# A change to a kernel

A Trainium2 kernel in raw Bass. Each change is traced through the code before it is run; then its result is given, and at the end why.

## The inputs

From the reference program:

~~~python
D_MODEL = 1024
BATCH = 1
SEQ = 512
DEPTH = 1
DSA_PATTERNS = ((128, 1), (512, 4), (2048, 16))
DSA_GROUPS = 3
DSA_HEADS = 8
DSA_HEAD_DIM = 64
DSA_WIDTH = DSA_HEADS * DSA_HEAD_DIM
DSA_BLOCK = 128
ROPE_THETA = 10000.0
GDN_HEADS = 8
GDN_KEY_DIM = 64
GDN_VAL_DIM = 64
GDN_K_WIDTH = GDN_HEADS * GDN_KEY_DIM
GDN_V_WIDTH = GDN_HEADS * GDN_VAL_DIM
GDN_CONV = 4
GDN_CHUNK = 64
NORM_EPS = 1e-6
IN_SIZES = (
    DSA_GROUPS * 3 * DSA_WIDTH,
    DSA_WIDTH,
    2 * GDN_K_WIDTH + GDN_V_WIDTH,
    GDN_V_WIDTH,
    GDN_HEADS,
    GDN_HEADS,
    D_MODEL,
    D_MODEL,
)
IN_WIDTH = sum(IN_SIZES)
GRID_W = 64
CTX_LEN = 256
HEAD_DIM = D_MODEL // 16
A_HEADS = 4
B_HEADS = 4
C_HEADS = 8
A_WIDTH = A_HEADS * HEAD_DIM
B_WIDTH = B_HEADS * HEAD_DIM
C_WIDTH = C_HEADS * HEAD_DIM
MIX_WIDTH = A_WIDTH + B_WIDTH + C_WIDTH
HGRN_CHUNK = 16
HGRN_F_FLOOR = 1e-20
RWKV_W_RANK = 64
RWKV_A_RANK = 64
RWKV_G_RANK = 128
RWKV_LN_EPS = 64e-5
NA_WIN_ROWS = 8
NA_WIN_COLS = 16
def setup_inputs(seed=0):
    out = dict(first_inputs(seed))
    for name, value in second_inputs(seed + 1).items():
        if name != "x":
            out[name + "_2"] = value
    return out
def setup_inputs(seed=0):
    import zlib
    import numpy as np
    out = dict(_drawn_inputs(seed))
    spreads = {}
    factors = {'gdn_norm_w': 3.034,
     'ctx_2': 13.748,
     'norm1_gain_2': 8.0,
     'norm2_gain_2': 37.808,
     'b_ada_2': 2.973,
     'hgrn_gn_gain_2': 64.0,
     'rwkv_w_up_2': 30.384,
     'rwkv_a0_2': 8.0,
     'rwkv_kk_scale_2': 200.0,
     'rwkv_k_a_2': 8.0,
     'rwkv_ln_gain_2': 200.0,
     'rwkv_ln_bias_2': 200.0,
     'na_q_gain_2': 64.0,
     'na_k_gain_2': 64.0,
     'na_rpb_2': 200.0,
     'b_router_group_2': 64.0,
     'b_router_expert_2': 64.0,
     'c_ctx_2': 6.438,
     'rwkv_w0_2': 8.0}
    for name, (base, spread) in spreads.items():
        noise = np.random.default_rng([zlib.crc32(name.encode()), seed]).standard_normal(out[name].shape)
        drawn = base * np.exp(spread * noise) if base else spread * noise
        out[name] = jnp.asarray(drawn.astype(out[name].dtype))
    for name, factor in factors.items():
        out[name] = (out[name] * factor).astype(out[name].dtype)
    return out
~~~

## The kernel

This version passes the check below. Parts that the changes do not touch are left out, as marked.

~~~python
import math
from contextlib import ExitStack
import numpy as np
import concourse.bass as bass
from concourse import mybir
F32 = mybir.dt.float32
ALU = mybir.AluOpType
ACT = mybir.ActivationFunctionType
AX = mybir.AxisListType
P = 128
S = 512
CTX = 256
# ... lines 13 to 18 left out
HD = 64
# ... lines 20 to 34 left out
        self.eng, self.sem, self.n = eng, sem, 0
# ... lines 36 to 54 left out
        s.sem = dict(zip(names, self.handles))
# ... lines 56 to 64 left out
class Program:
    def __init__(self, sems, **engines):
        self.sems, self.engines = list(sems), engines
def in_turn(*parts, over=None, start=0.0):
    total = over or start + sum(share for share, prog in parts)
    spans, at = [], start
# ... lines 71 to 90 left out
def follow(*parts):
    total = sum(share for share, prog in parts)
    spans, at = [], 0.0
# ... lines 94 to 108 left out
        self.ring, self.tiles, self.at = ring, tiles, 0
# ... lines 110 to 126 left out
        at, i, g = min(waiting)
        waiting.remove((at, i, g))
        after = next(g, None)
# ... lines 130 to 157 left out
def projection(nc, K, h, tiles, banks, emptied=None, early=0, ready=None):
    n, first, ws = len(tiles), K.stream.take(len(tiles)), K.stream
    def place(t, out):
        bank, at, width = out[0], out[1], out[2]
# ... lines 162 to 205 left out
def feature_tile(to, ctx=True):
# ... lines 207 to 226 left out
        for i, (to, of) in enumerate(pieces):
# ... lines 228 to 231 left out
        for to, of in ((cos, consts["cos1"]), (sin, consts["sin1"])):
# ... lines 233 to 235 left out
        for to, of in late:
# ... lines 237 to 252 left out
        nc.scalar.activation(rate, rate, ACT.Exp, scale=-0.5).then_inc(sem["rooted"], 1)
# ... lines 254 to 281 left out
    nc.scalar.activation(rstd, rstd, ACT.Exp, scale=-0.5).then_inc(sem["rooted"], 1)
# ... lines 283 to 303 left out
        link = Chain(eng, sem["v"])
# ... lines 305 to 318 left out
        nc.scalar.activation(r1, r1, ACT.Exp, scale=-0.5).then_inc(sem["rooted"], 1)
        eng.wait_ge(sem["scaled"], 1)
        nc.scalar.activation(r12, r12, ACT.Ln, scale=1.0 / D, bias=K.eps).then_inc(sem["rooted"], 1)
        eng.wait_ge(sem["rooted"], 3)
        nc.scalar.activation(r12, r12, ACT.Exp, scale=-0.5).then_inc(sem["rooted"], 1)
# ... lines 324 to 327 left out
        link = Chain(eng, sem["v"])
# ... lines 329 to 342 left out
def last_norm(nc, K, x, hm, h_tok, gain, shift, wr, br, lg_t, lg, count1, loads, weights):
# ... lines 344 to 349 left out
        for to, of in loads:
# ... lines 351 to 379 left out
    def vector(eng, sem):
        yield 0.0
        def scale(k):
# ... lines 383 to 436 left out
def values(nc, K, h, v, z, banks):
    ws, parts, groups = K.stream, KD // 2, 3
# ... lines 439 to 480 left out
def rope(nc, K, tiles, n, cos, sin, banks, regrouped):
    nb, nt = len(banks), len(tiles)
    same = lambda x: x
# ... lines 484 to 490 left out
    def vector(eng, sem):
        for t, x in enumerate(tiles):
            yield (t + 0.5) / nt
            eng.wait_ge(sem["rotated"], t + 1)
            own, of_tables = (grouped, by_column) if t < regrouped else (same, same)
# ... lines 496 to 501 left out
def attention(nc, K, items, ready, s_sb, pt_sb, stat, take, sbanks, tbanks, mbank):
# ... lines 503 to 505 left out
    at = 4 * nseg
# ... lines 507 to 511 left out
    flat = [ch for group in chunks_of for ch in group]
# ... lines 513 to 515 left out
    steps = n_pairs + 2
# ... lines 517 to 569 left out
    def vector(eng, sem):
        link = Chain(eng, sem["v"])
# ... lines 572 to 587 left out
        def invert(p):
            eng.wait_ge(sem["exped"], 2 * p + 2)
            if p >= 2:
                eng.wait_ge(sem["mixed"], p - 1)
            nc.vector.reciprocal(inv[:, p % 2], den[:, p % 2]).then_inc(sem["inverse"], 1)
# ... lines 593 to 647 left out
        sem = st.sem
# ... lines 649 to 744 left out
def dilated_join(nc, K, z, order, far, stat, far_stat, gated, banks):
    low, den = stat[:, 0], stat[:, 1]
    cols = lambda x: x.rearrange("p t h -> p (t h)")
    def tensor(eng, sem):
        yield 0.0
        for t in range(TT):
            rows = slice(32 * t, 32 * t + 32)
# ... lines 752 to 767 left out
            ins.then_inc(sem["spread"], 1)
# ... lines 769 to 772 left out
    def vector(eng, sem):
        link = Chain(eng, sem["v"])
# ... lines 775 to 778 left out
        near, both = cols(low[:, 0]), cols(low[:, 1])
        link(nc.vector.tensor_tensor(both, near, cols(far_stat[:, 0]), ALU.min))
        nc.vector.tensor_tensor(near, both, near, ALU.subtract)
        nc.vector.tensor_tensor(both, both, cols(far_stat[:, 0]), ALU.subtract).then_inc(sem["diffed"], 1)
# ... lines 783 to 789 left out
        nc.vector.tensor_tensor(both, both, cols(den[:, 0]), ALU.mult).then_inc(sem["weighed"], 1)
        natural = lambda x: x.rearrange("p a i -> p i a")
        for m in range(4):
            yield 0.48 + 0.14 * m
            eng.wait_ge(sem["spread"], m + 1)
# ... lines 795 to 804 left out
    def sb(name, shape, stack=top):
        return stack.enter_context(nc.sbuf_tensor(name, shape, F32))
    h = sb("h1", [P, KD, S])
    K.gdn_gain = sb("gdn_gain", [P, S])
    held = ExitStack()
    def hold(name, shape):
        return held.enter_context(nc.sbuf_tensor(name, shape, F32, side="right"))
# ... lines 812 to 836 left out
        return nc.alloc_sbuf_tensor(name, shape, F32, side="right")
    K.vecs2, K.rows2, K.reset = sb("vecs2", [P, N_VECS2]), sb("rows2", [P, 768]), sb("reset", [P, T2])
    at = 0
# ... lines 840 to 843 left out
    K.cond, K.b_ada, K.norm1, K.norm2 = take(16), take(48), take(8), take(8)
    K.hlb, K.mu, K.rw, K.na_gain, K.desc, K.eps_ln = take(8), take(9), take(18), take(2), take(8), take(1)
    K.count, K.one_row = take(SLOTS), take(N_EXP)
    K.mod, K.gains = sb("mod", [P, 48, 2]), sb("gains", [P, 3, KD])
def second_inputs(nc, K):
    K.far, K.inputs = ExitStack(), ExitStack()
    K.nqkv = [K.far.enter_context(nc.sbuf_tensor(n, shape, F32, side="right"))
              for n, shape in (("n_q", [P, 4, S]), ("n_k", [P, 4, T2]), ("n_v", [P, NCH, 512]))]
    K.h2 = K.inputs.enter_context(nc.sbuf_tensor("h2", [P, KD, T2], F32, side="right"))
ADA_GROUPS, ADA_PARTS, ADA_SLOTS = 3, 4, 4
# ... lines 854 to 857 left out
        at = 0.0
# ... lines 859 to 887 left out
def merge_stage(nc, K, a, h, x1, gatedB, merged):
# ... lines 889 to 892 left out
    wide, out = sb("ada_cond", [P, KD, 32]), sb("ada_out", [P, 2, 512])
    n_parts, banks = ADA_GROUPS * ADA_PARTS, 6
    after = {}
    for part in range(n_parts):
# ... lines 897 to 901 left out
    with Stage(nc, "merge", "gated", "taken", "v", *[f"ada{j}" for j in range(ADA_SLOTS)],
               "vecs", "zero", "silud", "used", "copied", "turned", "modded") as st:
        sem = st.sem
# ... lines 905 to 961 left out
        def _(act):
            act.wait_ge(sem["vecs"], 64)
            act.wait_ge(sem["zero"], 1)
            nc.scalar.activation(wide[:, :, 0:2], K.cond.rearrange("p (k c) -> p k c", c=2), ACT.Silu).then_inc(sem["silud"], 1)
            for x in range(KD):
# ... lines 967 to 970 left out
                for i in range(2 * x, 2 * x + 2):
                    for part in after.get(i, ()):
                        if part % ADA_PARTS == ADA_PARTS - 1:
# ... lines 974 to 977 left out
                            nc.scalar.activation(out[:, g % 2], K.psum[:, banks], ACT.Copy).then_inc(sem["copied"], 1)
            act.preload_act_table_set(LOG_EXP)
        @st.block.vector
        def _(dve):
# ... lines 982 to 987 left out
            nc.vector.memset(wide[:], 0.0).then_inc(sem["zero"], 1)
# ... lines 989 to 1003 left out
def out_project(nc, K, src, x, gain, banks, sums, buffers):
# ... lines 1005 to 1040 left out
    def scalar(eng, sem):
        for t in range(KD):
            yield (t + 1.3) / KD
            eng.wait_ge(sem["taken"], t + 1)
            for i in range(2):
# ... lines 1046 to 1048 left out
                nc.scalar.activation(to, x[:, t], ACT.Square, scale=gain[:, t:t + 1] if i else 1.0).then_inc(sem["squared"], 1)
# ... lines 1050 to 1077 left out
def last_project(nc, K, a, wide, mix_r, x, gain, mixed):
    sums, acc = 7, K.rstd[:, 1]
    bank = lambda t: t if t < 5 else t - 5
    def sync(eng, sem):
        yield 0.0
        for t in range(KD):
            eng.dma_start(wide[:, t], a["wo2"][t][:, 2:4]).then_inc(sem["loaded"], 16)
    def tensor(eng, sem):
# ... lines 1086 to 1088 left out
        for t in range(KD):
            if t >= 5:
                eng.wait_ge(sem["taken"], t - 4)
            for k in range(2):
                if t == 0 and k == 1:
                    eng.wait_ge(mixed, 2)
                m = nc.tensor.matmul(K.psum[:, bank(t)], wide[:, t, k], mix_r[:, k], start=(k == 0), stop=(k == 1))
# ... lines 1096 to 1112 left out
    def scalar(eng, sem):
        yield 1.0
        for t in range(KD):
            eng.wait_ge(sem["taken"], t + 1)
            if t >= 3:
                eng.wait_ge(sem["added"], t - 2)
            nc.scalar.activation(acc if t == 0 else K.tmp[:, t % 2], x[:, t], ACT.Square).then_inc(sem["squared"], 1)
    return Program(["loaded", "done", "taken", "squared", "added"], sync=sync, tensor=tensor, vector=vector, scalar=scalar)
def over_heads(ap, n=HD):
    shape = list(ap.shape) + [n]
    return ap.unsqueeze(len(ap.shape)).broadcast_to(shape)
def over_rows(ap, n):
    return ap.unsqueeze(1).broadcast_to([ap.shape[0], n] + list(ap.shape[1:]))
# ... lines 1126 to 1132 stand in the diff
    eh, lh = slice(early, early + HD), slice(late, late + HD)
    halves = (slice(0, HD), slice(HD, P))
    upper = early > 0
    top = LEVELS - 1
# ... lines 1137 to 1147 stand in the diff
    def row(g, i):
        bank = K.psum[:, seed_banks[2 * g + i // per_bank]]
# ... lines 1150 to 1167 stand in the diff
            nc.gpsimd.tensor_tensor(btw[:, lane], at[:, b, :, 0], over_rows(mask, 4), ALU.mult).then_inc(sem["between"], 1)
    def tensor(eng, sem):
        def products(s):
            b, lv, lane = steps[s]
            eng.wait_ge(sem["ycopied"], s + 1)
            if s >= 2:
                eng.wait_ge(sem["updated"], s - 1)
            bank = K.psum[:, banks[2 + s % 2]].rearrange("p (x i n) -> p x i n", x=2, i=4)
            for i in range(4):
                if lv == top:
                    m = nc.tensor.matmul(bank[eh, 1, i], yw[lh, lane, i], xt[lh, b, i, lh], start=True, stop=True)
                    continue
                for h in halves:
                    if lv < top - 1 or h == eh:
                        m = nc.tensor.matmul(bank[h, 0, i], xw[h, lane, 1, i], yw[h, lane, i], start=True, stop=True)
                if lv < top - 1:
                    continue
# ... lines 1185 to 1198 stand in the diff
                eng.wait_ge(sem["begun"], b + 1)
            if s >= lanes:
                eng.wait_ge(sem["updated"], s - lanes + 1)
            if s >= 2:
                eng.wait_ge(sem["ycopied"], s - 1)
            bank = K.psum[:, banks[s % 2], :4 * HD].rearrange("p (i n) -> p i n", i=4)
            for i in range(4):
                if lv == top:
                    m = nc.tensor.matmul(bank[lh, i], at[eh, b, i, 1], xw[eh, lane, 0, i], start=True, stop=True)
                    continue
# ... lines 1209 to 1241 stand in the diff
        def begin(s):
            b, lv, lane = steps[s]
            if s >= lanes:
                eng.wait_ge(sem["y"], s - lanes + 1)
# ... lines 1246 to 1272 stand in the diff
            bank = K.psum[:, banks[2 + s % 2]].rearrange("p (x i n) -> p x i n", x=2, i=4)
            if lv == top:
                nc.vector.tensor_scalar(xt[eh, b, :, lh], bank[eh, 1], -1.0, None, ALU.mult).then_inc(sem["updated"], 1)
            elif lv == top - 1:
                nc.vector.tensor_tensor(xw[eh, lane, 0], xw[eh, lane, 0], bank[eh, 0], ALU.subtract)
                nc.vector.tensor_tensor(xt[eh, b, :, eh], xw[eh, lane, 1], bank[eh, 1], ALU.subtract)
                nc.vector.tensor_tensor(xt[lh, b, :, lh], xw[lh, lane, 1], bank[lh, 1], ALU.subtract).then_inc(sem["updated"], 1)
            else:
                flat = lambda x: x.rearrange("p i n -> p (i n)")
                link(nc.vector.tensor_tensor(xw[:, lane, 0], xw[:, lane, 0], bank[:, 0], ALU.subtract))
                nc.vector.transpose(flat(xw[:, lane, 1]), flat(xw[:, lane, 0])).then_inc(sem["updated"], 1)
# ... lines 1284 to 1290 stand in the diff
def inverse_buffers(sb, name, lanes):
    return sb(name + "b", [P, lanes, 4, HD]), sb(name + "x", [P, lanes, 2, 4, HD]), sb(name + "y", [P, lanes, 4, HD])
def head_norm(nc, K, x, nt, nh, gain, square, stat, bias=None, eps=None, ready=None):
    def scalar(eng, sem):
        eng.preload_act_table_set(LOG_EXP)
        for t in range(nt):
            yield 0.1 * t
            nc.scalar.activation(square[:, t], x[:, t], ACT.Square).then_inc(sem["squared"], 1)
        yield 0.5
        eng.wait_ge(sem["summed"], 1)
        nc.scalar.activation(stat, stat, ACT.Ln, scale=1.0 / HD, bias=K.eps if eps is None else eps).then_inc(sem["rooted"], 1)
        eng.wait_ge(sem["rooted"], 1)
        nc.scalar.activation(stat, stat, ACT.Exp, scale=-0.5).then_inc(sem["rooted"], 1)
    def vector(eng, sem):
        link = Chain(eng, sem["v"])
        yield 0.4
        eng.wait_ge(sem["squared"], nt)
        nc.vector.tensor_reduce(stat, square.rearrange("p t (h d) -> p (t h) d", d=HD), AX.X, ALU.add).then_inc(sem["summed"], 1)
# ... lines 1309 to 1320 left out
def head_norm_stage(nc, K, name, x, nt, nh, gain, square, stat, bias=None, eps=None):
    weave(nc, name, head_norm(nc, K, x, nt, nh, gain, square, stat, bias, eps))
def rms(nc, K, tiles, n, gains, mean, banks):
    nb, nt = len(banks), len(tiles)
    groups = [range(g, min(g + 4, nt)) for g in range(0, nt, 4)]
    root = lambda t: K.psum[:, banks[t % nb], :n(t)]
    def scalar(eng, sem):
        for group in groups:
# ... lines 1329 to 1333 left out
            for t in group:
                yield (group[0] + 2.5) / nt
                eng.wait_ge(sem["summed"], t + 1)
                nc.scalar.activation(root(t), root(t), ACT.Ln, scale=mean, bias=K.eps).then_inc(sem["logged"], 1)
            for t in group:
                eng.wait_ge(sem["logged"], t + 1)
                nc.scalar.activation(root(t), root(t), ACT.Exp, scale=-0.5).then_inc(sem["rooted"], 1)
# ... lines 1341 to 1353 left out
def l2(nc, K, tiles, n, gains, floor, banks):
    nb, nt = len(banks), len(tiles)
    def scalar(eng, sem):
        for t, x in enumerate(tiles):
# ... lines 1358 to 1366 left out
            nc.scalar.activation(r, r, ACT.Exp, scale=-0.5).then_inc(sem["rooted"], 1)
# ... lines 1368 to 1386 left out
def gdn_logs(nc, K, ba, g, beta, g_scr):
    x, y = g_scr[:, 0].rearrange("p (t h) -> p t h", h=8), g_scr[:, 1].rearrange("p (t h) -> p t h", h=8)
    def vector(eng, sem):
        link = Chain(eng, sem["v"])
        yield 0.0
        link(nc.vector.tensor_tensor(x, ba[:, :, 8:16], over_rows(K.dt_bias, TT), ALU.add))
        nc.vector.tensor_tensor(y, ba[:, :, 8:16], over_rows(K.dt_bias, TT), ALU.add).then_inc(sem["x0"], 1)
# ... lines 1394 to 1400 left out
    def scalar(eng, sem):
# ... lines 1402 to 1406 left out
        nc.scalar.activation(y, y, ACT.Exp, scale=-1.0).then_inc(sem["e"], 1)
# ... lines 1408 to 1412 left out
def gdn_rows(nc, K, g, beta, g_scr, Gt, wide, qkv, q_e, kb_e, row_e, banks):
    bank_of = lambda i: banks[1 + i % 3]
    def gpsimd(eng, sem):
        yield 0.0
        nc.gpsimd.tensor_copy(wide[:, 0], over_heads(g[:].rearrange("p t h -> p (t h)"))).then_inc(sem["wide"], 1)
        nc.gpsimd.tensor_copy(wide[:, 1], over_heads(beta[:].rearrange("p t h -> p (t h)"))).then_inc(sem["wide"], 1)
    def tensor(eng, sem):
        yield 0.2
        eng.wait_ge(sem["wide"], 2)
# ... lines 1422 to 1424 left out
        for i in range(8):
# ... lines 1426 to 1433 left out
            ins.then_inc(sem[("rows", "betas")[which]], 1)
    def scalar(eng, sem):
        for m in range(4):
            yield 0.33 + 0.16 * m
            eng.wait_ge(sem["rows"], m + 1)
# ... lines 1439 to 1441 left out
    def vector(eng, sem):
        link = Chain(eng, sem["v"])
# ... lines 1444 to 1446 left out
        nc.vector.tensor_tensor(g_scr[:, 0], K.psum[:, banks[0], 32:64], Gt[:], ALU.subtract).then_inc(sem["less"], 1)
# ... lines 1448 to 1453 left out
    return Program(["wide", "sums", "rows", "betas", "exped", "keyed", "less", "v"], gpsimd=gpsimd, tensor=tensor, scalar=scalar, vector=vector)
def gdn_products(nc, K, g, Gt, qkv, kb_e, at, attn, dec, dec2, banks):
# ... lines 1456 to 1506 left out
    def gpsimd(eng, sem):
        for b in range(n):
# ... lines 1509 to 1513 left out
            nc.gpsimd.tensor_tensor(dec2[:, b % 2, 1], dec[:, b % 2], over_rows(K.upto, 4), ALU.mult).then_inc(sem["masked"], 1)
# ... lines 1515 to 1520 left out
    return Program([], vector=vector)
def gdn_scan(nc, K, xt, attn, q_e, kb_e, row_e, k_decay, v_beta, state, zz, vn, upd, o, banks):
    def tensor(eng, sem):
        for c in range(TT):
# ... lines 1525 to 1535 left out
            for hh in range(8):
                ins = nc.tensor.matmul(K.psum[:, banks[1], hh * HD:(hh + 1) * HD], xt[:, 2 * c + hh % 2, hh // 2], zz[:, hh * HD:(hh + 1) * HD], start=True, stop=True)
# ... lines 1538 to 1548 left out
    def vector(eng, sem):
        link = Chain(eng, sem["v"])
        yield 0.0
        nc.vector.memset(state[:], 0.0).then_inc(sem["state"], 1)
        for c in range(TT):
            yield (c + 0.2) / TT
            eng.wait_ge(sem["ks"], c + 1)
            nc.vector.tensor_tensor(zz[:], v_beta[:, c], K.psum[:, banks[0]], ALU.subtract).then_inc(sem["z"], 1)
            yield (c + 0.75) / TT
            eng.wait_ge(sem["kv"], c + 1)
            link(nc.vector.tensor_tensor(upd[:], K.psum[:, banks[3]].rearrange("p (m n) -> p m n", m=4), over_rows(K.head_ones, 4), ALU.mult))
# ... lines 1560 to 1563 left out
    def scalar(eng, sem):
        for c in range(TT):
# ... lines 1566 to 1569 left out
            nc.scalar.activation(vn[:], K.psum[:, banks[1]], ACT.Copy).then_inc(sem["vcopied"], 1)
            yield (c + 0.9) / TT
            eng.wait_ge(sem["out"], c + 1)
            nc.scalar.activation(o[:, c], K.psum[:, banks[2]], ACT.Copy).then_inc(sem["ocopied"], 1)
    return Program(["ks", "z", "vn", "vcopied", "kv", "out", "state", "v", "ocopied"], tensor=tensor, vector=vector, scalar=scalar)
def gdn_inputs(nc, K, a, h, ba, beta, w_ba, bank, rep):
# ... lines 1576 to 1588 left out
    def scalar(eng, sem):
        yield 1.0
        eng.wait_ge(sem["done"], 1)
        nc.scalar.activation(ba[:].rearrange("p t n -> p (t n)"), K.psum[:, bank, 0:64], ACT.Copy)
        nc.scalar.activation(beta[:], K.psum[:, bank, 0:64].rearrange("p (t n) -> p t n", n=16)[:, :, 0:8], ACT.Sigmoid)
    return Program(["loaded", "rep", "done"], sync=sync, tensor=tensor, scalar=scalar)
def gated_delta(nc, K, a, h, x1, join, held, gatedA, gatedB, merged):
    ph = ExitStack()
    def sb(name, shape, stack=ph):
# ... lines 1598 to 1601 left out
    part = lambda lo, size, how, **kw: pool[:, lo:lo + size].rearrange(how, **kw)
    qkv, dec = part(0, 6144, "p (t n) -> p t n", n=S), part(6144, 1024, "p (s i n) -> p s i n", s=2, i=4)
    dec2 = part(7168, 2048, "p (s w i n) -> p s w i n", s=2, w=2, i=4)
    xt, work = part(0, 4096, "p (b i n) -> p b i n", b=8, i=4), (part(4096, 1024, "p (l i n) -> p l i n", l=4, i=4),
# ... lines 1606 to 1609 left out
    small = pool[:, 8192:8192 + 3 * 32 * SEED].rearrange("p (x n c) -> p x n c", x=3, c=SEED)
    seeds = Seeds(sb("g_rep", [P, SEED, P]), small[:, 0], small[:, 1], small[:, 2])
    with ExitStack() as p2:
        x_c = sb("g_xc", [P, 2, S + 3], p2)
        weave(nc, "gp", conv(nc, K, h, x_c, qkv, range(4)), in_turn((27, join), (12, gdn_inputs(nc, K, a, h, ba, beta, w_ba, 4, seeds.rep)), over=45))
    held.close()
    at, attn = sb("g_at", [P, 8, 4, 2, HD]), x1[:].rearrange("p k n -> p (k n)").rearrange("p (b i n) -> p b i n", b=8, i=4)
    k_decay, v_beta = sb("g_kdecay", [P, TT, S]), sb("g_vbeta", [P, TT, S])
    q_e, kb_e, row_e = sb("g_qe", [P, 4, S]), sb("g_kbe", [P, 4, S]), sb("g_rowe", [P, 4, S])
    wide = x1[:].rearrange("p k n -> p (k n)").rearrange("p (w x n) -> p w x n", w=2, n=HD)
    heads = lambda x: x.rearrange("p (h d) -> p h d", d=HD)
    near = range(4)
    kd = g_scr[:, 0].rearrange("p (t h) -> p t h", h=8)
    chain = in_turn(
        (28, rms(nc, K, [qkv[:, t] for t in range(8)], lambda t: S, [HD ** -0.5] * 4 + [1.0] * 4, 1.0, near)),
        (6, gdn_logs(nc, K, ba, g, beta, g_scr)),
        (18, gdn_rows(nc, K, g, beta, g_scr, Gt, wide, qkv, q_e, kb_e, row_e, near)),
        (4, turns(nc, K, [qkv[:, 4 + m, c * P:(c + 1) * P] for c in range(TT) for m in range(4)],
                  lambda c, ps: nc.vector.tensor_tensor(heads(k_decay[:, c]), heads(ps), over_heads(kd[:, c]), ALU.mult), near)),
        (4, turns(nc, K, [qkv[:, 8 + m, c * P:(c + 1) * P] for c in range(TT) for m in range(4)],
# ... lines 1630 to 1636 stand in the diff
                  lambda m, ps: nc.vector.tensor_tensor(gatedB[:, m], ps, gatedB[:, m], ALU.mult), near)))
    zs = [Tile([(0, 0, S, part_of(0, S), True, gatedB[:, t].unsqueeze(1), S)]) for t in range(4)]
    weave(nc, "gx", chain, follow(
        (30, projection(nc, K, h, zs, (4, 4, 5, 5), emptied=K.z_emptied)),
        (82, merge_first(nc, K, h, gatedA, merged, K.rstd, gatedB, (6, 7)))), table=LOG_EXP)
    ph.close()
def conv(nc, K, h, x_c, qkv, banks):
    nt, ws = 12, K.stream
    first = ws.take(nt)
    def tensor(eng, sem):
        for t in range(nt):
            yield t / nt
            eng.wait_ge(ws.landed[(first + t) % ws.N], 16 * ((first + t) // ws.N + 1))
# ... lines 1650 to 1656 left out
    def scalar(eng, sem):
# ... lines 1658 to 1660 left out
        for t in range(nt):
# ... lines 1662 to 1665 left out
            nc.scalar.activation(x_c[:, t % 2, 3:], K.psum[:, banks[t % 4]], ACT.Copy).then_inc(sem["emptied"], 1)
# ... lines 1667 to 1670 left out
        link = Chain(eng, sem["v"])
# ... lines 1672 to 1683 left out
NCH = TC
# ... lines 1685 to 1690 left out
def hgrn_logs(nc, K, f, e, k, c, e_tot):
    lb, oml = K.hlb[:, 0:4], K.hlb[:, 4:8]
    def scalar(eng, sem):
# ... lines 1694 to 1701 left out
        nc.scalar.activation(e[:], e[:], ACT.Exp, scale=-1.0).then_inc(sem["a"], 1)
# ... lines 1703 to 1708 left out
        nc.scalar.activation(k[:], k[:], ACT.Exp, scale=-1.0)
# ... lines 1710 to 1713 left out
        nc.scalar.activation(f[:], f[:], ACT.Ln, scale=8.0).then_inc(sem["logf"], 1)
    def vector(eng, sem):
        link = Chain(eng, sem["v"])
        yield 0.0
        nc.vector.tensor_tensor(lb, lb, lb, ALU.subtract).then_inc(sem["l"], 1)
# ... lines 1719 to 1721 left out
        link(nc.vector.tensor_tensor(lb, lb, lb, ALU.subtract))
# ... lines 1723 to 1727 left out
        nc.vector.scalar_tensor_tensor(f[:], f[:], 0.0, e[:], ALU.min, ALU.subtract).then_inc(sem["x"], 1)
# ... lines 1729 to 1740 left out
        for n in (2, 3):
            link(nc.vector.tensor_copy(e_tot[:, n], chunks(c[:, n])[:, :, P - 1]))
            nc.vector.tensor_copy(e_tot[:, n - 2], chunks(c[:, n - 2])[:, :, P - 1])
            link(nc.vector.tensor_tensor(c[:, n], f[:, n], c[:, n], ALU.subtract))
            link(nc.vector.tensor_tensor(chunks(c[:, n]), chunks(c[:, n]), over_heads(e_tot[:, n], P), ALU.add))
    return Program(["l", "x", "v", "a", "b", "sig", "f", "logf"], scalar=scalar, vector=vector)
def hgrn_decays(nc, K, q, k, c, e, q_in, e_tot):
    def vector(eng, sem):
        yield 0.0
        eng.wait_ge(K.h_emptied, 6)
        for n in range(4):
            nc.vector.tensor_tensor(chunks(e[:, n]), over_heads(e_tot[:, n], P), chunks(c[:, n]), ALU.subtract).then_inc(sem["d"], 1)
# ... lines 1753 to 1766 left out
def turns(nc, K, jobs, emit, banks, taken=None):
    groups = [jobs[i:i + 4] for i in range(0, len(jobs), 4)]
# ... lines 1769 to 1785 left out
def hgrn_levels(nc, K, q, k, c, acc, e, f, banks):
    parts = [x[:].rearrange("p n t -> p (n t)")[:, i * 2 * S:(i + 1) * 2 * S].rearrange("p (n t) -> p n t", n=2)
# ... lines 1788 to 1790 left out
    def halves(x, lv):
# ... lines 1792 to 1797 left out
        shape = [P, 2, S // (2 * b), b]
        return early.broadcast_to(shape), late.broadcast_to(shape)
    def vector(eng, sem):
# ... lines 1801 to 1811 left out
        def diff(i):
# ... lines 1813 to 1819 left out
            nc.vector.tensor_tensor(to[0], c1[0], late, ALU.subtract).then_inc(sem["diffed"], 1)
            to = halves(KK[i % 3], lv)
            nc.vector.tensor_tensor(to[0], c0[0], early, ALU.subtract)
            nc.vector.tensor_tensor(to[1], c1[1], late, ALU.subtract).then_inc(sem["diffed"], 1)
        def factors(i):
# ... lines 1825 to 1830 left out
            nc.vector.tensor_tensor(late, halves(k[:, 2:4, CTX:], lv)[1], late, ALU.mult).then_inc(sem["factors"], 1)
# ... lines 1832 to 1842 left out
        for at in pick(n_items - 1):
            yield at
    def scalar(eng, sem):
        for i in range(1, n_items):
# ... lines 1847 to 1850 left out
            nc.scalar.activation(KK[i % 3], KK[i % 3], ACT.Exp, scale=-1.0).then_inc(sem["kexp"], 1)
# ... lines 1852 to 1866 left out
def hgrn_states(nc, K, k_outT, ig, q_in, acc, e_tot, kv, states, o, banks):
# ... lines 1868 to 1894 left out
    def vector(eng, sem):
        link = Chain(eng, sem["v"])
        for j in range(NCH):
            yield 0.4 * (j + 0.7) / NCH
            eng.wait_ge(sem["kv"], j + 1)
            nc.vector.tensor_tensor(kv[:, j], K.psum[:, banks[j % 2]].rearrange("p (n x) -> p n x", n=4), over_rows(K.head_ones, 4), ALU.mult).then_inc(sem["masked"], 1)
# ... lines 1901 to 1913 left out
    def scalar(eng, sem):
        for t in range(TT):
            yield 0.77 + 0.07 * t
            eng.wait_ge(sem["out"], t + 1)
            nc.scalar.activation(o[:, t], K.psum[:, banks[2 + t % 2], 0:256], ACT.Copy).then_inc(sem["copied"], 1)
    return Program(["kv", "masked", "state", "v", "out", "copied"], tensor=tensor, vector=vector, scalar=scalar)
def hgrn_norm(nc, K, o, square, stat, gain, gate):
    def scalar(eng, sem):
# ... lines 1922 to 1928 left out
        nc.scalar.activation(stat, stat, ACT.Ln, scale=1.0 / HD, bias=K.eps).then_inc(sem["rooted"], 1)
        eng.wait_ge(sem["rooted"], 1)
        nc.scalar.activation(stat, stat, ACT.Exp, scale=-0.5).then_inc(sem["rooted"], 1)
# ... lines 1932 to 1934 left out
    def vector(eng, sem):
        link = Chain(eng, sem["v"])
        yield 0.33
        eng.wait_ge(sem["squared"], TT)
        nc.vector.tensor_reduce(stat, square.rearrange("p t (h d) -> p (t h) d", d=HD), AX.X, ALU.add).then_inc(sem["summed"], 1)
# ... lines 1940 to 1949 left out
def hgrn(nc, K, h2, mix, others, x1):
    ph = ExitStack()
    def sb(name, shape, stack=ph):
# ... lines 1953 to 1962 left out
    near, far = range(4), range(4, 8)
# ... lines 1964 to 1976 left out
NA_BLOCKS, NA_COLS, NA_KEYS, NA_FIRST = 4, 16, 32, (0, 8, 24, 32)
# ... lines 1978 to 1988 left out
        for to, of in loads:
# ... lines 1990 to 2001 left out
def neighbourhood(nc, K, q, k, v, vw, mix, table, none, s_sb, pt_sb, stat):
# ... lines 2003 to 2022 left out
    def take(p, ps, inverse, link):
        to = by_column(mix[:, p % 4])[:, p // 4]
        rows = lambda x: x.rearrange("p (r n) -> p r n", n=NA_COLS)
# ... lines 2026 to 2059 left out
        link = Chain(eng, sem["v"])
# ... lines 2061 to 2085 left out
    return Program([], scalar=scalar, vector=vector)
# ... lines 2087 to 2106 left out
        (8, rwkv_gates(nc, K, p_mix, up_w, g_T, bank)), over=50)
def rwkv(nc, K, ph, p_mix, kk, v_T, g_T, up_w, mix, filler, rep):
    def sb(name, shape, stack=ph):
# ... lines 2110 to 2122 left out
        link = Chain(eng, sem["v"])
# ... lines 2124 to 2169 left out
        nc.scalar.activation(stat, stat, ACT.Ln, scale=1.0 / HD, bias=K.eps_ln).then_inc(sem["rooted"], 1)
        eng.wait_ge(sem["rooted"], 1)
        nc.scalar.activation(stat, stat, ACT.Exp, scale=-0.5).then_inc(sem["rooted"], 1)
# ... lines 2173 to 2178 left out
def rwkv_direction(nc, K, d, up_w, r_, k_, p_mix, kk, v_T, bonus, y, filler, rep):
    ph = ExitStack()
    def sb(name, shape, stack=ph):
        return stack.enter_context(nc.sbuf_tensor(f"r{d}_{name}", shape, F32))
    at, bt = sb("at", [P, NCH, 4, 2, HD]), sb("bt", [P, NCH, 4, P])
# ... lines 2184 to 2189 left out
        both = sb("c", [P, 2, 2, T2], p2)
# ... lines 2191 to 2197 left out
    xt = sb("xt", [P, NCH, 4, P])
    with ExitStack() as p2:
        invert_stage(nc, K, f"ri{d}", at, xt, NCH, d * HD, inverse_buffers(lambda n, shape: sb(n, shape, p2), "inv", 3),
                     Seeds(rep, *(sb(n, [P, 4 * NCH, SEED], p2) for n in ("own", "seed", "part"))), lanes=3)
# ... lines 2202 to 2208 left out
def rwkv_rates(nc, K, d, up_w, p_mix, kk, k_, kd, ak, lw, ci, ce, e_tot, bias, bonus, banks):
    rows = slice(d * HD, (d + 1) * HD)
# ... lines 2211 to 2232 left out
        link = Chain(eng, sem["v"])
# ... lines 2234 to 2293 left out
        then = next(rest)
# ... lines 2295 to 2318 left out
def rwkv_products(nc, K, d, kke, koT, bt, cd, xt, v_T, re, e_tot, y, kz, wu, moves):
    LAT = range(CT, NCH)
    with Stage(nc, f"rw{d}", "keyed", "kcopied", "solved", "scopied", "moved", "mtaken", "read", "rtaken", "begun", "btaken", "v") as st:
        sem = st.sem
        @st.block.tensor
        def _(pe):
# ... lines 2325 to 2334 left out
            def solve(j):
                pe.wait_ge(sem["kcopied"], j + 1)
                if j >= 2:
                    pe.wait_ge(sem["scopied"], j - 1)
                bank = K.psum[:, 2 + j % 2].rearrange("p (w h n) -> p w h n", w=2, h=4)
                rhs = kz[:, j % 2].rearrange("p w (h n) -> p w h n", h=4)
                for hh in range(4):
                    ins = nc.tensor.matmul(bank[:, :, hh], xt[:, j, 2 * (hh % 2) + hh // 2], rhs[:, :, hh], start=True, stop=True)
                ins.then_inc(sem["solved"], 1)
# ... lines 2344 to 2373 left out
                ins.then_inc(sem["begun"], 1)
# ... lines 2375 to 2385 left out
                    act.wait_ge(sem["begun"], j - CT + 1)
# ... lines 2387 to 2398 left out
                            act.wait_ge(sem["begun"], j - 2 - CT)
# ... lines 2400 to 2418 left out
                    dve.wait_ge(sem["begun"], lat + 1)
# ... lines 2420 to 2424 left out
        sem = st.sem
# ... lines 2426 to 2461 left out
def rwkv_scores(nc, K, d, r_, kk, kd, ak, both, bias, at, bt, cd, spare, small, banks):
# ... lines 2463 to 2469 left out
    eh, lh = slice(early, early + half), slice(late, late + half)
# ... lines 2471 to 2510 left out
    def vector(eng, sem):
        def take(u):
            j, kt = units[u]
            eng.wait_ge(sem["scored"], u + 1)
            for qt in range(2 if j >= CT else 1):
                mask = (K.before, K.upto)[qt] if d == 0 else (K.after, K.from_)[qt]
                if kt == 0 and qt == 0:
                    for rows in (eh, lh):
                        wide = over_rows(over_rows(mask[rows, rows], 2), 2)
# ... lines 2520 to 2596 left out
    one = [scr[:, :, 56 + i] for i in range(8)]
# ... lines 2598 to 2602 left out
        eng.wait_ge(sem["both"], 1)
# ... lines 2604 to 2611 left out
        link = Chain(eng, sem["v"])
# ... lines 2613 to 2631 left out
        chosen(nc, both, f12, fg).then_inc(sem["both"], 1)
# ... lines 2633 to 2638 left out
        eng.wait_ge(sem["both"], 1)
# ... lines 2640 to 2655 left out
N_EXTRA = 2 * S // SLOTS
# ... lines 2657 to 2702 left out
def experts(nc, K, a, x1, mod, gains, out, result):
    RANKS = 7
    ph = ExitStack()
    def sb(name, shape, stack=ph, dt=F32):
# ... lines 2707 to 2711 left out
    lots, lots_i = sb("m_lots", [P, 2, N_EXTRA]), sb("m_lots_i", [P, N_EXTRA], dt=mybir.dt.int32)
# ... lines 2713 to 2718 left out
        lg, both = sb("m_lg", [P, TT, 36], p2), sb("m_both", [P, N_EXP, TT], p2)
# ... lines 2720 to 2732 left out
def last_rows(nc, K, x1, fetched, result, pos, weights, gain, out):
    half = TT // 2
    with Stage(nc, "mf", *[f"soft{i}" for i in range(2 * TT)], "weighed", "summed", "turned", "added", "stored") as st:
        sem = st.sem
# ... lines 2737 to 2757 left out
        def _(dve):
            def total(t):
# ... lines 2760 to 2792 left out
        for c, parts in enumerate(self.tiles):
# ... lines 2794 to 2796 left out
        for tile, k, at, of in self.tiles[c]:
# ... lines 2798 to 2808 left out
        self.hid_t, self.rows = one("hid_t", [P, FT, 2 * SLOTS]), K.tmp[:].rearrange("p a n -> p (a n)")
# ... lines 2810 to 2814 left out
def lot_gather(nc, K, W, h_tok, both, ks=range(KD)):
# ... lines 2816 to 2851 left out
        sem = st.sem
# ... lines 2853 to 2956 left out
        sem = st.sem
# ... lines 2958 to 3017 left out
def second_block(nc, K, a, x1, out):
    ph = ExitStack()
    def sb(name, shape, stack=ph):
        return stack.enter_context(nc.sbuf_tensor(name, shape, F32))
    mod, gains = K.mod, K.gains
    with ExitStack() as p1:
# ... lines 3024 to 3055 left out
        wide = sb("wo2", [P, KD, 2, P], pr)
# ... lines 3057 to 3062 left out
def build(nc, a, out):
    Stage.turn = 0
    K = Kept()
# ... lines 3066 to 3068 left out
    K.psum = top.enter_context(nc.psum_tensor("psum", [P, 8, 512], F32))
    K.const = const = sb("const", [P, 8, P])
    K.ident, K.ones, K.head_ones, K.rot, K.upto, K.before, K.from_, K.after = (const[:, i] for i in range(8))
    K.level = sb("level", [P, LEVELS, P])
    K.halves = K.level[:].rearrange("p l n -> p (l n)")[:, :8 * HD].rearrange("p (l n) -> p l n", n=HD)
# ... lines 3074 to 3085 left out
    flat = lambda x: x.rearrange("p k n -> p (k n)")
# ... lines 3087 to 3104 left out
def rows(v):
# ... lines 3106 to 3132 left out
def second_arrays(c, ctx, c_ctx, norm1_gain, norm2_gain, w_ada, b_ada, w_in, w_out, hgrn_lb_logits, hgrn_gn_gain,
# ... lines 3134 to 3139 left out
    parts = w_ada[0].reshape(ADA_PARTS, KD // ADA_PARTS, P, ADA_GROUPS, 4, 512).transpose(3, 0, 2, 1, 4, 5)
# ... lines 3141 to 3157 left out
    row = (2 * np.arange(4)[None, :] + np.arange(2)[:, None]).reshape(-1)
# ... lines 3159 to 3205 left out
~~~

## The check

Each version is built for the chip and then run in the instruction-level simulator with its race detector on. The run must end, and the outputs must be finite and agree with the reference within bounds. A version can fail by a data race, a semaphore race, a deadlock, NaN or inf, wrong values, a read of memory that it has not written, or a refusal by the build. The simulator fills memory that was never written with NaN and refuses most reads of bytes that still belong to an earlier tile.

## Change 1, to the kernel above

~~~diff
--- before.py
+++ after.py
@@ -1126,7 +1126,7 @@
 class Seeds:
     def __init__(self, rep, own, x, t):
         self.rep, self.own, self.x, self.t = rep, own, x, t
-SEED, FIRST_LEVEL = 8, 3
+SEED, FIRST_LEVEL, PRELUDE = 8, 3, 0.4
 def invert(nc, K, at, xt, n_batch, early, work, lanes, banks, seeds, seed_banks, apart):
     btw, xw, yw = work
     late = HD - early
@@ -1137,11 +1137,12 @@
     levels = range(FIRST_LEVEL, LEVELS)
     groups = n_batch // lanes
     steps = [(lanes * g + lane, lv, lane) for g in range(groups) for lv in levels for lane in range(lanes)]
-    n_it = 4 * lanes
     assert groups == 2
-    rows = range(1, SEED) if upper else range(SEED - 2, -1, -1)
+    lots = 2 if apart else 1
+    n_it = 4 * n_batch // lots
+    rows = range(SEED - 2, -1, -1) if upper else range(1, SEED)
     per_bank = S // (n_it * SEED)
-    parts = (btw, yw)
+    by_pool = lanes if apart else 2
     eye, own = K.levelc[:, 7, 0:SEED], K.levelc[:, 6]
     def masked(s):
         return sum(lv < top for b, lv, lane in steps[:s + 1])
@@ -1150,18 +1151,21 @@
         return bank[:, i % per_bank * n_it * SEED:(i % per_bank + 1) * n_it * SEED].rearrange("p (n c) -> p n c", c=SEED)
     def of_group(x, g):
         return x[:, g * n_it:(g + 1) * n_it]
-    total = len(steps)
+    total, pre = len(steps), PRELUDE
+    def when(x):
+        return pre + (1 - pre) * min(1.0, x / total)
     def gpsimd(eng, sem):
         yield 0.0
-        for lane in range(lanes):
+        nc.gpsimd.tensor_copy(seeds.x[:], over_rows(eye, lots * n_it)).then_inc(sem["eyed"], 1)
+        for lane in range(lanes - by_pool, lanes):
             ins = nc.gpsimd.tensor_tensor(yw[:, lane], at[:, lanes + lane, :, 0], over_rows(own, 4), ALU.mult)
         ins.then_inc(sem["cut"], 1)
         for s, (b, lv, lane) in enumerate(steps):
             if lv == top:
                 continue
-            yield max(0, s - 1) / total
+            yield when(max(0, s - 1))
             if s == 0:
-                eng.wait_ge(sem["packed"], 1)
+                eng.wait_ge(sem["laid"], 1)
             if s >= lanes:
                 eng.wait_ge(sem["y"], s - lanes + 1)
             mask = K.levelc[:, (3 if upper else 0) + lv - FIRST_LEVEL]
@@ -1185,14 +1189,28 @@
                 for h in halves:
                     m = nc.tensor.matmul(bank[h, 1, i], yw[h, lane, i], xw[h, lane, 1, i], start=True, stop=True)
             m.then_inc(sem["xy"], 1)
-        yield 0.0
-        for g in range(groups):
+        def lay(g):
+            eng.wait_ge(sem["cut0"], 1)
+            if g == 1 or not apart:
+                eng.wait_ge(sem["cut"], 1)
+            for n, (x, lane, i) in enumerate((x, lane, i) for x in ((btw, yw)[g:g + 1] if apart else (btw, yw)) for lane in range(lanes) for i in range(4)):
+                for h in halves:
+                    m = nc.tensor.matmul(row(g, SEED - 1)[h, n], x[h, lane, i], eye[h], start=True, stop=True)
+            m.then_inc(sem["laid"], 1)
+        def spread(g):
             eng.wait_ge(sem["packed"], g + 1)
             for i, r in enumerate(rows):
                 m = nc.tensor.matmul(row(g, i), seeds.rep[:, r], of_group(seeds.own, g), start=True, stop=True)
             m.then_inc(sem["spread"], 1)
+        yield 0.0
+        lay(0)
+        yield 0.2 * pre
+        spread(0)
+        if apart:
+            lay(1)
+            spread(1)
         for s, (b, lv, lane) in enumerate(steps):
-            yield s / total
+            yield when(s)
             if lv < top:
                 eng.wait_ge(sem["between"], masked(s))
             if lv == FIRST_LEVEL:
@@ -1209,33 +1227,36 @@
                 for h in halves:
                     m = nc.tensor.matmul(bank[h, i], btw[h, lane, i], xw[h, lane, 0, i], start=True, stop=True)
             m.then_inc(sem["y"], 1)
-            yield (s + 0.5) / total
+            yield when(s + 0.5)
             if s >= 1:
                 products(s - 1)
         products(total - 1)
     def scalar(eng, sem):
+        yield 0.0
+        nc.scalar.activation(xt[lh, :, :, eh], own[lh].unsqueeze(1).unsqueeze(1).broadcast_to([HD, n_batch, 4, HD]), ACT.Copy, scale=0.0)
         for s, (b, lv, lane) in enumerate(steps):
-            yield (s + 0.5) / total
+            yield when(s + 0.5)
             eng.wait_ge(sem["y"], s + 1)
             if s == 0:
-                eng.wait_ge(sem["packed"], groups)
+                eng.wait_ge(sem["laid"], lots)
             if s >= lanes:
                 eng.wait_ge(sem["xy"], s - lanes + 1)
             h = lh if lv == top else slice(0, P)
             nc.scalar.activation(yw[h, lane], K.psum[h, banks[s % 2], :4 * HD].rearrange("p (i n) -> p i n", i=4), ACT.Copy).then_inc(sem["ycopied"], 1)
     def vector(eng, sem):
         link = Chain(eng, sem["v"])
+        def cut(to, b):
+            n = to.shape[1]
+            return nc.vector.tensor_tensor(to, at[:, b:b + n, :, 0], own.unsqueeze(1).unsqueeze(1).broadcast_to([P, n, 4, HD]), ALU.mult)
         def pack(g):
-            part = parts[g][:].rearrange("p l i (g c) -> p (l i) c g", c=SEED)
-            to = of_group(seeds.own, g)
-            link(nc.vector.tensor_reduce(to, part, AX.X, ALU.add))
-            nc.vector.tensor_tensor(to, to, over_rows(eye, n_it), ALU.subtract).then_inc(sem["packed"], 1)
+            eng.wait_ge(sem["laid"], g + 1)
+            nc.vector.tensor_tensor(of_group(seeds.own, g), row(g, SEED - 1), over_rows(eye, n_it), ALU.subtract).then_inc(sem["packed"], 1)
         def solve(g, i):
             if i == 0:
                 eng.wait_ge(sem["spread"], g + 1)
             r = rows[i]
-            cols = slice(0, r + 1) if upper else slice(r, SEED)
-            n = r + 1 if upper else SEED - r
+            cols = slice(r, SEED) if upper else slice(0, r + 1)
+            n = SEED - r if upper else r + 1
             x, part = of_group(seeds.x, g), of_group(seeds.t, g)[:, :, 0:n]
             link(nc.vector.tensor_tensor(part, row(g, i)[:, :, cols], x[:, :, cols], ALU.mult))
             link(nc.vector.tensor_reduce(x[:, :, r:r + 1], part, AX.X, ALU.add, negate=True))
@@ -1246,27 +1267,28 @@
                 eng.wait_ge(sem["updated"], s - 2 * lanes + 1)
             wide = lambda x: x.rearrange("p i (g c) -> p i g c", c=SEED)
             seed = seeds.x[:, 4 * b:4 * b + 4].unsqueeze(2).broadcast_to([P, 4, HD // SEED, SEED])
-            link(nc.vector.tensor_tensor(wide(xw[:, lane, 0]), seed, wide(over_rows(own, 4)), ALU.mult))
+            link(nc.vector.tensor_tensor(wide(xw[:, lane, 1]), seed, wide(over_rows(own, 4)), ALU.mult))
             flat = lambda x: x.rearrange("p i n -> p (i n)")
-            nc.vector.transpose(flat(xw[:, lane, 1]), flat(xw[:, lane, 0])).then_inc(sem["begun"], 1)
-        yield 0.0
-        nc.vector.tensor_tensor(btw[:], at[:, 0:lanes, :, 0], own.unsqueeze(1).unsqueeze(1).broadcast_to([P, lanes, 4, HD]), ALU.mult).then_inc(sem["cut0"], 1)
-        nc.vector.tensor_copy(seeds.x[:], over_rows(eye, 2 * n_it))
-        nc.vector.memset(xt[lh, :, :, eh], 0.0)
-        eng.wait_ge(sem["cut0"], 1)
+            nc.vector.transpose(flat(xw[:, lane, 0]), flat(xw[:, lane, 1])).then_inc(sem["begun"], 1)
+        yield 0.0
+        ins = cut(btw[:], 0)
+        if by_pool < lanes:
+            ins = cut(yw[:, 0:lanes - by_pool], lanes)
+        ins.then_inc(sem["cut0"], 1)
+        yield 0.1 * pre
         pack(0)
-        eng.wait_ge(sem["cut"], 1)
-        pack(1)
+        eng.wait_ge(sem["eyed"], 1)
         for i in range(len(rows)):
+            yield pre * (0.3 + 0.5 * i / len(rows))
             solve(0, i)
-        if not apart:
-            for i in range(len(rows)):
-                solve(1, i)
+            if apart and i == 2:
+                pack(1)
         for s in range(lanes):
+            yield pre * 0.85
             begin(s)
         solved = 0
         for s, (b, lv, lane) in enumerate(steps):
-            yield min(1.0, (s + 1.8) / total)
+            yield when(s + 1.8)
             if s + 2 < total and s + 2 >= lanes and steps[s + 2][1] == FIRST_LEVEL:
                 begin(s + 2)
             eng.wait_ge(sem["xy"], s + 1)
@@ -1284,7 +1306,7 @@
             if apart and solved < len(rows):
                 solve(1, solved)
                 solved += 1
-    return Program(["cut", "cut0", "packed", "spread", "begun", "between", "y", "ycopied", "xy", "updated", "v"],
+    return Program(["eyed", "cut", "cut0", "laid", "packed", "spread", "begun", "between", "y", "ycopied", "xy", "updated", "v"],
                    gpsimd=gpsimd, tensor=tensor, scalar=scalar, vector=vector)
 def invert_stage(nc, K, name, at, xt, n_batch, early, work, seeds, lanes=4):
     weave(nc, name, invert(nc, K, at, xt, n_batch, early, work, lanes, range(4), seeds, range(4, 8), True))
@@ -1630,7 +1652,7 @@
                   lambda c, ps: nc.vector.tensor_tensor(heads(v_beta[:, c]), heads(ps), over_heads(beta[:, c]), ALU.mult), near)),
         (34, gdn_products(nc, K, g, Gt, qkv, kb_e, at, attn, dec, dec2, near)),
         (3, gdn_fold(nc, K, kb_e, row_e)),
-        (52, invert(nc, K, at, xt, 8, 0, work, 4, near, seeds, near, False)),
+        (55, invert(nc, K, at, xt, 8, 0, work, 4, near, seeds, near, False)),
         (36, gdn_scan(nc, K, xt, attn, q_e, kb_e, row_e, k_decay, v_beta, state, zz, vn, upd, o, near)),
         (13, head_norm(nc, K, o, TT, 8, K.gdn_gain[:], square, g_scr[:, 1], ready=(K.z_gated, 1))),
         (5, turns(nc, K, [o[:, c, m * P:(m + 1) * P] for m in range(4) for c in range(TT)],
~~~

### Trace

1. Diff in order.
 - `SEED` line: adds `PRELUDE` = 0.4.
 - Setup: `lots`, `n_it = 4 * n_batch // lots`, `rows` directions exchanged, `by_pool` replaces `parts`.
 - Pool: copies `eye` into `seeds.x` (increments `eyed`), cuts only lanes `lanes - by_pool..`, and waits `laid` instead of `packed`.
 - PE: `lay` multiplies the cut blocks by `eye` into `row(g, SEED - 1)`; `spread` becomes a function.
 - ACT: zeroes `xt[lh, :, :, eh]` with a scaled Copy, and waits `laid >= lots`.
 - DVE: `cut` may also fill part of `yw`; `pack` reads PSUM; column slices exchanged; `begin` writes `xw` 1 first and transposes into 0; `pack(1)` moves inside the solve loop.
 - Names `eyed` and `laid`; a share goes from 52 to 55.

2. Shapes. For the gated-delta call, n_batch 8, lanes 4, apart False: lots 1, n_it 32, per_bank 512 // 256 = 2. `row(0, i)` uses bank index i // 2, so i = 0..7 gives 0..3, inside `near`. Rows 0..6 hold the spreads and row 7 holds the lay, the second half of bank 3. For the apart call, lanes 3 and two groups give n_batch 6: n_it 12, per_bank 512 // 96 = 5; index 7 lands in bank 2g + 1 at columns 192..287, rows 5 and 6 at 0..191. Nothing overlaps.

3. Does `lay` fill what `pack` reads? Not apart: n runs over btw lanes 0..3 then yw lanes 0..3, four i each: 0..31, both halves, so 128 partitions by 32 by 8. Apart: one buffer, 0..11. Order 4*b holds, since yw lane l carries batch lanes + l. Each matmul has K = 64 and M = 64, with stationary, moving and output on the same half; the single-shot `start=True` needs no accumulated bits. Complete.

4. Is the algebra still right? The old seed was N[p, c], its own block. The new output is out[m, c] = sum over k with k % 8 = c of x[k, m], which is the transposed block, because the mask keeps only the own block. Subtracting `eye` gives N^T - I. `solve` sets X[p, r] = -sum own[r, c] X[p, c]; the -1 on the diagonal supplies the identity. Transposing turns the triangle over, so for `upper` False rows 1..7 with columns 0..r, n = r + 1: exactly the exchanged `rows`, `cols` and `n`. Rows left alone (0, or 7 for upper) keep `eye`. The result is the transpose of the old X, and `begin` stores it in `xw` 1, with the 32x32 transpose giving `xw` 0. The 8-blocks lie inside 32-blocks on the diagonal, so both halves hold what they held before.

5. Who writes each operand of `lay` first? `btw` is cut by DVE. With by_pool 2, DVE cuts yw lanes 0..1 from `at[:, 4:6]` and Pool cuts lanes 2..3 from `at[:, 6:8]`; disjoint and complete. `cut0` rides on the later DVE instruction, and DVE is a strict FIFO; `cut` rides on Pool's last instruction. `lay(0)` waits `cut0`, and `cut` too when not apart. With apart, `lay(0)` needs only `btw`, and `lay(1)` waits `cut`. Covered.

6. Are `btw` and `yw` overwritten too early? Pool's first `btw` product waits `laid >= 1`; ACT's first `yw` copy waits `laid >= lots`, 2 when apart. Later trips on each queue follow. DVE no longer reads either buffer, so dropping the `packed` waits there loses nothing.

7. Could PE and DVE meet in a bank? `pack(0)` reads row 7 after `laid` 1, and `spread(0)`, which writes the same bank, waits `packed` 1. Apart: `lay(1)` and `spread(1)` use bank indices 2 and 3, while `solve(0, *)` reads 0 and 1. `pack(1)` reads index 3 after `laid` 2, and `spread(1)` waits `packed` 2. Not apart: step 0 writes bank 0 only after `begun` 1, which DVE issues after all seven solves. No meeting.

8. Deadlock? Apart, PE: lay(0), spread(0) on packed 1, lay(1), spread(1) on packed 2. DVE: cut, pack(0), solve(0, 0..2) on spread 1, pack(1) on laid 2, solve(0, 3..6). `lay(1)` needs only the cuts and precedes the spread(1) wait, so no cycle. Main-loop solves of group 1 run after s = 0..6, and `begin(12)` comes at s = 10. Not apart, position values rise: cut 0, pack 0.04, spread 0.08, solve 0.12, begin 0.34, step 0 at 0.4. Each wait points at an earlier or equal position.

9. Same-engine reads after the swap. `xw` 1 is written under `link` before the transpose reads it. `xw` 0 now comes from an unlinked transpose, and the Trainium skill's Vector page says DRAIN does not make such a read safe. The first reader on DVE is the update, `xw[:, lane, 0]` minus bank, after `xy >= s + 1`. That count needs products(s), which needs `ycopied`, `y`, and PE's wait on `begun`, the transpose's own increment. The order exists. For overwriting, `begin` waits `y` and `updated` before both writes.

10. `seeds.x` is now written by Pool. DVE waits `eyed` before the first solve, and every column of all 24 or 32 blocks is set. In the gated-delta pool `small[:, 1]` lies at 8448..8703, inside `dec2[:, 1]`, last used by `gdn_products`. Could Pool write it while DVE still reads? The ordering in `in_turn` is left out. The old Pool code at the same place read `at`, made in `gdn_products`, with no wait of its own, and `gdn_rows` reads `g` and `beta` on Pool likewise, so the passing kernel must hold each engine at a part's start. The same serves ACT's early write to `xt` over `qkv`.

11. ACT zeroing: Copy with scale 0.0 of the finite constant `own[lh]` gives 0 over [64, n_batch, 4, 64]; source and target share partitions. Copy is filler in every table set. That quarter, rows lh and columns eh, is touched by no other write: the updates take eh/eh, lh/lh and eh/lh. No count in the part needs it, and ACT's later `ycopied` increments follow it in the queue.

12. Other reads: `rep[:, 7]` is new for the gated-delta call, whose loader is left out; the rwkv calls already used 1..7 and 0..6 of theirs. `eye` as a moving operand sits with F32 buffers from the `sb` helpers; its declaration is left out. Two more semaphores are small against the 256 on the core, of which some are reserved; the handle count is left out.

13. Weighing: no printed line gives a fault. The riskiest new access is Pool's early write of `seeds.x`, closed by `eng.wait_ge(sem["eyed"], 1)` for its readers and by the part ordering for what lay there before. Remaining doubt rests on unseen lines: part ordering for ACT, and `rep[:, 7]`. The forecast is that it passes.

Verdict before the run: it passes the check (chance of passing: 82 in 100).

### Result

The version passed the check. It also gave the right result on a Trainium2 chip.

## Why change 1 passed

A near version failed with a data race:

~~~text
RaceCondition: Serialization hazard (Pool instruction with Q7 core 4 writing SBUF partitions 64-79 then Pool instruction with Q7 core 0 writing SBUF partitions 64-79): the earlier instruction is Pool instruction #30 and engine Pool is only synchronized with Pool instructions through #26 when the current instruction issues; two Q7 cores both reading, or both writing, the same 16 SBUF partitions at the same time can corrupt data and hang the Pool engine (seen on trn2 hardware). Make the Pool engine wait for the earlier instruction's completion before it issues the current one.
Earlier instruction:
[cut]
~~~

From that version to this one:

~~~diff
--- before.py
+++ after.py
@@ -1167,6 +1167,4 @@
             if s == 0:
                 eng.wait_ge(sem["laid"], 1)
-            if s == lanes:
-                nc.gpsimd.memset(xt[lh, :, :, eh], 0.0)
             if s >= lanes:
                 eng.wait_ge(sem["y"], s - lanes + 1)
@@ -1235,4 +1233,6 @@
         products(total - 1)
     def scalar(eng, sem):
+        yield 0.0
+        nc.scalar.activation(xt[lh, :, :, eh], own[lh].unsqueeze(1).unsqueeze(1).broadcast_to([HD, n_batch, 4, HD]), ACT.Copy, scale=0.0)
         for s, (b, lv, lane) in enumerate(steps):
             yield when(s + 0.5)
~~~

The quarter `xt[lh, :, :, eh]` must be zeroed somewhere once DVE drops its `nc.vector.memset(xt[lh, :, :, eh], 0.0)`. This version puts it on ScalarE: `nc.scalar.activation(xt[lh, :, :, eh], own[lh]..., ACT.Copy, scale=0.0)`, at the head of `scalar`.

The near version issued `nc.gpsimd.memset(xt[lh, :, :, eh], 0.0)` inside the Pool loop at `s == lanes`, between masked products that write `btw[:, lane]` on all 128 partitions. The message names two Pool writes of partitions 64-79, one by Q7 core 4 and one by core 0. Core 4 fits an operand that starts at partition 0, core 0 one that starts at 64. With `early` 0, `lh` is 64..127, so the later write is the memset, the only Pool operand printed in `invert` that starts at 64, and the earlier one is likely the product just before it, s = 3 where `lanes` is 4; the instructions themselves are cut from the message. Pool was synchronised only through #26, and #30 was the earlier one.

The rule comes from the message: two Q7 cores may not both read, or both write, the same 16 partitions at the same time; it names partitions, not addresses. The GPSIMD page adds that consecutive Pool instructions are no barrier between cores. Pool's remaining printed operands here, the outputs `seeds.x[:]`, `yw[:, lane]` and `btw[:, lane]` and the inputs `eye`, `at`, `own` and `mask`, all start at partition 0, so each core keeps its own partitions. ScalarE has no such cores.

The trace in hindsight. Step 11 checked the deciding line and found the ScalarE write legal and disjoint, but treated it only as a zero fill; no step asked which start partition each Pool instruction has, the risk the near version met. Step 5's `by_pool` cuts and step 10's Pool copy are safe on that count, which the trace did not test. Recounted: 32 blocks by 8 columns is 256, two rows per bank; 24 blocks over two lots give 12, five rows per bank; `begin(12)` comes at s = 10. Steps 10 and 12 rested on left-out lines: the start ordering of parts and `rep[:, 7]`. The simulator pass and the right chip result settle both for this kernel.

To carry over. When a fill or copy on a partition half moves between engines, check on Pool that its start partition matches its unsynchronised Pool neighbours; Q7 cores count from the operand's start, so a start at 64 puts another core on the same 16 partitions.
